# A change to a kernel

A Trainium2 kernel in raw Bass for eight cores. Each change is traced through the code before it is run; then its result is given, and at the end why.

## The inputs

From the reference program:

~~~python
D_MODEL = 1024
BATCH = 8
SEQ = 2048
DEPTH = 4
DEC_BATCH = 32
DEC_SEQ = 4
PAST_LEN = 16384
PAGE_SIZE = 128
N_A_LAYERS = DEPTH // 2
N_B_LAYERS = DEPTH - N_A_LAYERS
POOL_WINDOWS = (2, 4, 8, 16)
N_POOL_GROUPS = len(POOL_WINDOWS)
POOL_WIDTH = D_MODEL
POOL_GROUP = POOL_WIDTH // N_POOL_GROUPS
POOL_BUF = max(POOL_WINDOWS) - 1
MLA_HEADS = 8
QK_NOPE = 128
QK_ROPE = 64
V_HEAD = 128
KV_RANK = 256
Q_RANK = 384
MLA_WIDTH = MLA_HEADS * V_HEAD
MLA_SCALE = (QK_NOPE + QK_ROPE) ** -0.5
ROPE_THETA = 10000.0
Q_BLOCK = 128
MEM_TOKENS = 256
MEM_HEADS = 4
MEM_HEAD_DIM = 128
MEM_WIDTH = MEM_HEADS * MEM_HEAD_DIM
MEM_SCALE = MEM_HEAD_DIM ** -0.5
IN_A = 2 * POOL_WIDTH + 2 * MEM_WIDTH
IN_B = Q_RANK + MLA_WIDTH + 2 * MEM_WIDTH
OUT_W = POOL_WIDTH + MEM_WIDTH
EPS = 1e-6
def setup_inputs(seed: int = 0) -> dict:
    key = jax.random.key(seed)
    ks = jax.random.split(key, 32)
    f32 = jnp.float32
    def nrm(k, shape, scale=1.0):
        return jax.random.normal(k, shape, f32) * scale
    def gain(k, shape):
        return 1.0 + 0.02 * jax.random.normal(k, shape, f32)
    n_pages = PAST_LEN // PAGE_SIZE
    n_used = DEC_BATCH * n_pages
    n_pool = n_used + max(1, n_used // 4)
    page_table = jax.random.permutation(ks[7], n_pool)[:n_used].reshape(DEC_BATCH, n_pages).astype(jnp.int32)
    return {
        'x_prompt': nrm(ks[0], (BATCH, SEQ, D_MODEL)),
        'x_sample': nrm(ks[1], (DEC_BATCH, DEC_SEQ, D_MODEL)),
        'state_pool': nrm(ks[2], (N_A_LAYERS, DEC_BATCH, POOL_BUF, POOL_WIDTH)),
        'cache_ckv': nrm(ks[3], (n_pool, PAGE_SIZE, KV_RANK)),
        'cache_krope': nrm(ks[4], (n_pool, PAGE_SIZE, QK_ROPE)),
        'cache_mem_k': nrm(ks[5], (DEPTH, DEC_BATCH, MEM_TOKENS, MEM_HEADS, MEM_HEAD_DIM)),
        'cache_mem_v': nrm(ks[6], (DEPTH, DEC_BATCH, MEM_TOKENS, MEM_HEADS, MEM_HEAD_DIM)),
        'page_table': page_table,
        'mem_prompt': nrm(ks[8], (BATCH, MEM_TOKENS, D_MODEL)),
        'g_norm': gain(ks[9], (DEPTH, D_MODEL)),
        'w_in_a': nrm(ks[10], (N_A_LAYERS, D_MODEL, IN_A), D_MODEL ** -0.5),
        'w_pool_grp': nrm(ks[11], (N_A_LAYERS, N_POOL_GROUPS, POOL_GROUP, POOL_GROUP), POOL_GROUP ** -0.5),
        'pool_scale': gain(ks[12], (N_A_LAYERS, POOL_WIDTH)),
        'w_in_b': nrm(ks[13], (N_B_LAYERS, D_MODEL, IN_B), D_MODEL ** -0.5),
        'g_q_latent': gain(ks[14], (N_B_LAYERS, Q_RANK)),
        'w_q_up': nrm(ks[15], (N_B_LAYERS, Q_RANK, MLA_HEADS * (QK_NOPE + QK_ROPE)), Q_RANK ** -0.5),
        'g_kv_in': gain(ks[16], (D_MODEL,)),
        'w_kv_down': nrm(ks[17], (D_MODEL, KV_RANK + QK_ROPE), D_MODEL ** -0.5),
        'g_kv_latent': gain(ks[18], (KV_RANK,)),
        'w_k_up': nrm(ks[19], (KV_RANK, MLA_HEADS, QK_NOPE), KV_RANK ** -0.5),
        'w_v_up': nrm(ks[20], (KV_RANK, MLA_HEADS, V_HEAD), KV_RANK ** -0.5),
        'g_mem': gain(ks[21], (DEPTH, D_MODEL)),
        'w_mem_k': nrm(ks[22], (DEPTH, D_MODEL, MEM_WIDTH), D_MODEL ** -0.5),
        'w_mem_v': nrm(ks[23], (DEPTH, D_MODEL, MEM_WIDTH), D_MODEL ** -0.5),
        'w_out': nrm(ks[24], (DEPTH, OUT_W, D_MODEL), OUT_W ** -0.5),
        'g_final': gain(ks[25], (D_MODEL,)),
    }
~~~

## The kernel

This version passes the check below. Parts that the changes do not touch are left out, as marked.

~~~python
import numpy as np
from contextlib import ExitStack
import concourse.bass as bass
import concourse.mybir as mybir
from concourse.bass_utils import run_bass_kernel_spmd
F32 = mybir.dt.float32
BF16 = mybir.dt.bfloat16
I32 = mybir.dt.int32
AF = mybir.ActivationFunctionType
ALU = mybir.AluOpType
AX = mybir.AxisListType
NCORES = 8
D = 1024
SEQ = 2048
HALF = 1024
NSB = 4
NST = 4
NS = NSB * NST
NH = HALF + NS
NPG = 128
EPS = 1e-6
MEM_SCALE = 128 ** -0.5
MLA_SCALE = 192 ** -0.5
POOL_W = (2, 4, 8, 16)
CACHE_ROWS = 5120 * 128
G_NORM, G_KV, G_MEM, G_PS, G_Q = 0, 32, 40, 72, 88
WB = 2688
ENGINES = ('pe', 'act', 'dve', 'pool', 'sp')
class Count:
# ... lines 30 to 37 left out
    def mark(self, name, *events):
        step = 1 if name in ENGINES else 16
        self.val[name] = self.val.get(name, 0) + step
        for ev in events:
            self.at[ev] = (name, self.val[name])
        return self.handle(name), step
    def due(self, eng, *events):
        need = {}
        if self.table is not None:
            for ev in events:
                name, v = self.table[ev]
                need[name] = max(need.get(name, 0), v)
        return self.fresh(eng, need)
    def own(self, eng):
        return self.fresh(eng, {eng: self.val[eng]} if self.val.get(eng) else {})
# ... lines 53 to 65 left out
        self.name, self.n, self.prev = name, n, prev
    def full(self, by=''):
        return ('full', self.name, self.n, by)
    def free(self, by):
        return ('free', self.name, self.n, by)
class Plan:
# ... lines 72 to 74 left out
    def put(self, kind, *args):
        self.steps.append((kind, args))
    def take(self, name, *by):
        n = self.uses.get(name, 0)
        prev = tuple(('free', name, n - 1, e) for e in self.by[name]) if n else ()
        self.uses[name] = n + 1
        self.by[name] = by
        return Hold(name, n, prev)
    def next(self, name, n):
        v = self.turn.get(name, 0) % n
        self.turn[name] = (v + 1) % n
        return v
    def bank(self, *by):
        return self.take(self.next('sbank', self.width), *by)
    def slot(self, name, n, *by):
        i = self.next(name, n)
        return i, self.take('%s%d' % (name, i), *by)
def chunks(hf):
    c = [(0, 512), (512, 512)]
    if hf == 1:
        c.append((HALF, NS))
    return c
def schedule():
# ... lines 98 to 104 stand in the diff
    for mt in range(2):
        T = P.take('tok%d' % mt, 'dve')
        P.put('mem_norm', mt, T)
# ... lines 108 to 110 left out
    for l in range(4):
        MN = P.take('memn', 'pe')
        P.put('mem_gain', l, MN)
        for which in range(2):
# ... lines 115 to 125 left out
        for (c0, n) in chunks(hf):
            P.put('norm', hf, c0, n, X, RS, P.bank('act'), [sqs() for _ in range(8)])
    def make_h(hf, gcol, X, RS, first=True):
        H = {}
        for (c0, n) in chunks(hf):
            if first:
                P.put('n_inv', c0, n, RS)
            H[c0] = P.take('h%d' % c0, 'pe')
            P.put('make_h', hf, c0, n, gcol, X, RS, H[c0])
        return H
    def mem_gen(hf, l, H, M):
        for h in range(4):
            s, W = P.slot('wm', 2, 'pe')
            P.put('m_w', l, h, s, W)
            for (c0, n) in chunks(hf):
                samp = n == NS
                Q = None if samp else P.take('qm', 'pe')
                P.put('m_q', hf, l, h, c0, n, s, W, H[c0], P.bank('act'), Q)
                yield
                G = None if samp else P.take('sgm', 'dve')
# ... lines 146 to 149 left out
                PT = []
                for mt in range(2):
                    PT.append(P.take('ptm%d' % mt, 'pe'))
                    P.put('m_s', l, h, mt, P.bank('act'), Q, PT[mt])
                    yield
                MN = P.take('mnat', 'pe')
                P.put('m_o', l, h, P.bank('dve'), P.bank('dve'), PT, MN)
# ... lines 157 to 171 stand in the diff
        P.width = 4
        todo = []
        def square():
            c0, n, kc = todo.pop(0)
            P.put('nsq', hf, l, c0, n, kc, RS, BN[c0], *sqs())
        for dp in range(4):
            s, W = P.slot('wsl', 2, 'pe')
# ... lines 179 to 189 left out
        P.width = 7
# ... lines 191 to 199 left out
    def layer_a(hf, l, X, RS):
        if l == 0:
            RS = P.take('rstd', 'dve')
            norm_rstd(hf, X, RS)
        H = make_h(hf, G_NORM + l * 8, X, RS)
        M = {c0: P.take('mix%d' % c0, 'pe') for (c0, n) in chunks(hf)}
        mg = mem_gen(hf, l, H, M)
        T = [P.take('tok%d' % i, 'st') for i in range(2)] if hf else None
        for g in range(4):
# ... lines 209 to 211 left out
            U = P.take('uext', 'dve', 'pe') if hf else P.take('uext', 'dve')
            G = P.take('sg', 'dve')
            C = P.take('usc', 'pe') if hf else None
            P.put('a_halo', hf, l, g, U)
            for (c0, n) in chunks(hf):
                for oc in range(2):
# ... lines 218 to 230 stand in the diff
                    next(mg, None)
                    next(mg, None)
                    if c0 == oc == 0:
                        move_page('stg')
        if hf:
            P.put('a_pst_out', l, T)
# ... lines 237 to 247 stand in the diff
            KB[t] = P.take('krb', 'pe')
            P.put('kv', hf, t, s, W, H[(t // 4) * 512], P.bank('act', 'dve'), i, KT, P.take('sq0', 'act'),
                  P.take('sm1', 'dve'), KB[t])
            if t:
                P.put('kv_tp', hf, t - 1, KB[t - 1], P.take(7, 'dve'))
        P.put('kv_tp', hf, t, KB[t], P.take(7, 'dve'))
    def samples(Q, OT):
        G = {}
        def gather(k):
            if k < NPG // 2:
                G[k] = P.slot('pgs', 2, 'pe')
                P.put('s_g', k, *G[k])
# ... lines 260 to 274 stand in the diff
        P.put('s_end', P.take('ols', 'pe'), P.take(7, 'dve'), OT)
        yield
    def layer_b(hf, j, X, RS):
        l = 2 + j
        H = make_h(hf, G_NORM + l * 8, X, RS, j == 1)
        P.width = 3
        M = {c0: P.take('mix%d' % c0, 'pe') for (c0, n) in chunks(hf)}
        s, W = P.slot('wsl', 2, 'pe')
        P.put('cq_w', j, s, W)
        CQ = P.take('cqn', 'pe')
        for (c0, n) in chunks(hf):
            P.put('cq', j, c0, n, s, W, H[c0], [P.take(i, 'act', 'dve') for i in range(3)], P.take(3, 'act'),
                  [sqs() for _ in range(3)], P.take('rden', 'dve'), CQ)
        mg = mem_gen(hf, l, H, M)
        Q = P.take('Qs', 'pe') if hf else None
        SG = P.take('sgs', 'dve') if hf else None
        OT = P.take('olTs', 'pe') if hf else None
        sg = tail = None
        count = 0
# ... lines 294 to 299 left out
        for ip, heads in enumerate(passes):
            if hf and ip == 1:
                sg = samples(Q, OT)
            for h, cl in enumerate(heads):
                s, W = P.slot('wsl', 2, 'pe')
                P.put('b_w', j, h, s, W)
                for (c0, n) in cl:
# ... lines 307 to 311 left out
                    GB = SG if samp else P.slot('sgB', 2, 'dve')[1]
# ... lines 313 to 322 left out
                    O = [P.take(i, 'dve') for i in (3, 4, 5, 6)]
                    pt = {}
                    def score(i):
                        pt[i] = P.slot('pT', 3, 'pe')
# ... lines 327 to 341 stand in the diff
                    ON = P.take('onat', 'pe')
                    P.put('b_norm', O, ON)
                    tail = (h, c0, n, s, W, P.take('ol', 'pe'), GB, M[c0])
        P.put('b_tp', ON, P.take(7, 'dve'), tail[5])
        P.put('b_out', *tail, P.bank('dve'))
        for _ in mg:
            pass
        if hf:
            for _ in sg:
                pass
# ... lines 352 to 374 stand in the diff
        P.put('gfin', hf)
        YT = {}
# ... lines 377 to 384 stand in the diff
    def __init__(self, nc, es):
        def din(name, shape, dt=F32):
# ... lines 387 to 389 left out
        self.x_d = din("x", [128, 8, SEQ]); self.xs_d = din("xs", [128, 8, NS]); self.sp_d = din("sp", [2, NSB * 15, D])
# ... lines 391 to 393 left out
        self.cmk_d = din("cmk", [4, NSB, 128, 1024]); self.cmv_d = din("cmv", [4, NSB, 128, 1024])
# ... lines 395 to 411 left out
        def sb(name, shape, dt, stack=es):
            return stack.enter_context(nc.sbuf_tensor('s_' + name, list(shape), dt))
        self.xT = sb("xT", [128, 8, NH], F32)
        self.hT = sb("hT", [128, 8, NH], BF16)
        self.mixT = sb("mixT", [128, 12, NH], BF16)
# ... lines 417 to 420 left out
        self.sqb = sb("sqb", [128, 2, 512], BF16)
        self.wsl = sb("wsl", [128, 2, 4096], BF16)
        self.wg2 = sb("wg2", [128, 2, 512], BF16)
# ... lines 424 to 431 stand in the diff
        self.rden = sb("rden", [128, 512], F32); self.tsb = sb("tsb", [128, 512], F32)
        self.identf = sb("identf", [128, 128], F32); self.identb = sb("identb", [128, 128], BF16)
        self.onesb = sb("onesb", [128, 128], BF16); self.tri = sb("tri", [128, 128], BF16); self.mask4 = sb("mask4", [128, 4], BF16)
# ... lines 435 to 440 stand in the diff
        with ExitStack() as st:
            self.ptb = sb("ptb", [128, NSB * NPG], I32, st)
# ... lines 443 to 472 left out
                self.ytok = sb("ytok", [128, 2, 1024], F32, s2)
                self.glat = sb("glat", [128, 256], F32, s2); self.cosks = sb("cosks", [4, 32], F32, s2); self.sinks = sb("sinks", [4, 32], F32, s2)
            self.pgb = sb("pgb", [128, 16, 576], BF16, st)
        self.psF = es.enter_context(nc.psum_tensor("psF", [128, 7, 512], F32))
# ... lines 477 to 481 left out
    def ps(self, B):
        return self.psF[:, B.name, :]
    def w512(self, s):
# ... lines 485 to 490 stand in the diff
        return self.wsl[:, s, 0:2560].rearrange("p (k n) -> p k n", n=320)
    def wout(self, s):
        return self.wsl[:, s, 0:3072].rearrange("p (k n) -> p k n", n=256)
    def wgrp(self, s):
        return self.wg2[:, s, :].rearrange("p (k n) -> p k n", n=256)
    def wq(self, s):
        return self.wsl[:, s, 0:1152].rearrange("p (k n) -> p k n", n=384)
# ... lines 498 to 505 left out
    def bt(self, ap, t):
        return ap.rearrange("p (b t) -> p b t", t=t)
SB_ = 1039
def pe_program(pe, C, m, steps):
    for k, a in steps:
# ... lines 511 to 534 left out
        elif k == 'norm':
            hf, c0, n, X, RS, B, sq = a
# ... lines 537 to 540 left out
        elif k == 'nsq':
            hf, l, c0, n, kc, RS, B, i, SQ = a
            for s in C.due('pe', SQ.full(), *B.prev): pe.wait_ge(*s)
            pe.matmul(m.ps(B)[:, 0:n], m.onesb[:], m.sqb[:, i, 0:n], start=kc == 0, stop=kc == 7).then_inc(*C.mark('pe', SQ.free('pe'), B.full()))
        elif k == 'a_u' or k == 'a_g':
            hf, l, g, oc, c0, n, s_, W, H, B = a[:10]
# ... lines 547 to 559 left out
        elif k == 'a_mix':
            hf, l, g, oc, c0, n, s_, W, PL, B, G, M = a
# ... lines 562 to 574 left out
        elif k == 'm_s':
            l, h, mt, B, Q, PT = a
# ... lines 577 to 579 left out
        elif k == 'm_o':
            l, h, B, Bd, PT, MN = a
            for s in C.due('pe', PT[0].full(), PT[1].full(), ('mv', l), 'onecols', *B.prev): pe.wait_ge(*s)
            for t in range(4):
# ... lines 584 to 586 left out
                for mt in range(2):
                    ins = pe.matmul(o, m.pTm[:, mt, t * 128:(t + 1) * 128], m.mv_all[:, l, mt, h, :], start=mt == 0, stop=mt == 1)
                if t == 1:
                    ins.then_inc(*C.mark('pe', B.full()))
            ins.then_inc(*C.mark('pe', Bd.full(), PT[0].free('pe'), PT[1].free('pe')))
        elif k == 'm_t':
            h, c0, n, PB, MN, G, M = a
            for s in C.due('pe', MN.full(), *PB.prev): pe.wait_ge(*s)
# ... lines 595 to 614 stand in the diff
            w = m.wout(s_)
            for kc in range(12):
                ins = pe.matmul(m.ps(B)[:, 0:n], w[:, kc, dcc * 128:(dcc + 1) * 128], m.mixT[:, kc, c0:c0 + n], start=kc == 0, stop=kc == 11)
            ins.then_inc(*C.mark('pe', B.full(), W.free('pe'), M.free('pe')))
        elif k == 'kv':
            hf, t, s_, W, H, B, i, KT, SQ, SM, KB = a
            n = 128 if t < 8 else NST
            cols = slice(t * 128, t * 128 + 128) if t < 8 else slice(HALF + (t - 8) * 4, HALF + (t - 7) * 4)
# ... lines 623 to 685 left out
        elif k == 'b_tp':
            ON, PB, OL = a
# ... lines 688 to 721 left out
        elif k == 's_tp':
            g, G, P, PB, PT = a
# ... lines 724 to 730 left out
        elif k == 's_pv':
            g, i, G, PT, O = a
            for s in C.due('pe', PT.full(), *O.prev): pe.wait_ge(*s)
            if G is not None:
# ... lines 735 to 738 left out
                ins.then_inc(*C.mark('pe', O.full(), PT.free('pe'), G.free('pe')))
            else:
                for b in range(NSB):
                    ins = pe.matmul(m.ps(O)[b * 32:b * 32 + 32, 0:256], m.pST[0:4, b * 32:b * 32 + 32], m.cnat_n[0:4, b, 1:257], start=True, stop=True)
                ins.then_inc(*C.mark('pe', O.full(), PT.free('pe')))
        elif k == 's_end':
            OS, PB, OT = a
# ... lines 746 to 749 left out
        elif k == 'sv':
# ... lines 751 to 753 left out
            for h in range(8):
                for cc in range(2):
                    ins = pe.matmul(m.ps(B)[:, h * NS:(h + 1) * NS], w[:, cc, h * 128:(h + 1) * 128], m.olTs[:, cc, :, h, :], start=cc == 0, stop=cc == 1)
            ins.then_inc(*C.mark('pe', B.full(), W.free('pe'), OT.free('pe')))
        elif k == 'final':
# ... lines 759 to 768 stand in the diff
        if k == 'phase':
            for s in C.due('act', *[('end', a[0], e) for e in C.names], *a[1:]): act.wait_ge(*s)
            C.reached('act', ('end', a[0], 'act'))
        elif k == 'mem_norm':
            mt, T = a
            for s in C.due('act', T.full()): act.wait_ge(*s)
            act.activation(out=m.memb[:, mt, :], in_=m.memtok[:, mt, :], func=AF.Square, bias=0.0, scale=1.0,
                           accum_out=m.small[:, mt:mt + 1]).then_inc(*C.mark('act'))
            for s in C.own('act'): act.wait_ge(*s)
            act.activation(out=m.small[:, 2 + mt:3 + mt], in_=m.small[:, mt:mt + 1], func=AF.Sqrt, scale=1.0 / D,
                           bias=EPS).then_inc(*C.mark('act', ('memrt', mt)))
# ... lines 780 to 788 left out
        elif k == 'norm':
            hf, c0, n, X, RS, B, sq = a
            for kc in range(8):
                for s in C.due('act', *X[c0], *sq[kc][1].prev): act.wait_ge(*s)
                act.activation(out=m.sqb[:, sq[kc][0], 0:n], in_=m.xT[:, kc, c0:c0 + n], func=AF.Square, bias=0.0,
                               scale=1.0).then_inc(*C.mark('act', sq[kc][1].full()))
# ... lines 795 to 797 left out
        elif k == 'nsq':
            hf, l, c0, n, kc, RS, B, i, SQ = a
            for s in C.due('act', ('x', hf, l, c0, kc), *SQ.prev): act.wait_ge(*s)
            act.activation(out=m.sqb[:, i, 0:n], in_=m.xT[:, kc, c0:c0 + n], func=AF.Square, bias=0.0,
                           scale=1.0).then_inc(*C.mark('act', SQ.full()))
# ... lines 803 to 806 left out
        elif k == 'a_u':
            hf, l, g, oc, c0, n, s_, W, H, B, U, Cs = a
            for s in C.due('act', B.full(), *U.prev): act.wait_ge(*s)
            if n == NS:
                act.copy(out=m.bt(m.uext[:, oc, SB_:SB_ + 76], 19)[:, :, 15:19], in_=m.bt(m.ps(B)[:, 0:NS], 4)).then_inc(
                    *C.mark('act', B.free('act'), U.full('act')))
            else:
                act.copy(out=m.uext[:, oc, 15 + c0:15 + c0 + n], in_=m.ps(B)[:, 0:n]).then_inc(*C.mark('act', B.free('act'), U.full('act')))
        elif k == 'a_g':
            hf, l, g, oc, c0, n, s_, W, H, B, G, ti, TH = a
            for s in C.due('act', B.full(), *TH.prev): act.wait_ge(*s)
            act.activation(out=m.th[:, ti, 0:n], in_=m.ps(B)[:, 0:n], func=AF.Tanh, bias=0.0, scale=0.5).then_inc(*C.mark('act', TH.full()))
        elif k == 'm_q':
            hf, l, h, c0, n, s_, W, H, B, Q = a
            if n == NS:
                for s in C.due('act', B.full(), *([('qmTsx', l - 1)] if l else [])): act.wait_ge(*s)
                act.copy(out=m.qmTs[:, h, :], in_=m.ps(B)[:, 0:n]).then_inc(*C.mark('act', B.free('act'), ('qmTs', l)))
# ... lines 824 to 826 left out
        elif k == 'm_g':
            hf, l, h, c0, n, s_, W, H, B, G, ti, TH = a
            for s in C.due('act', B.full(), *TH.prev): act.wait_ge(*s)
            act.activation(out=m.th[:, ti, 0:n], in_=m.ps(B)[:, 0:n], func=AF.Tanh, bias=0.0, scale=0.5).then_inc(*C.mark('act', TH.full()))
        elif k == 'm_s':
            l, h, mt, B, Q, PT = a
# ... lines 833 to 843 stand in the diff
            for s in C.due('act', B.full(), *SQ.prev, *SM.prev): act.wait_ge(*s)
            act.activation(out=m.sqb[0:n, 0, 0:256], in_=m.ps(B)[0:n, 0:256], func=AF.Square, bias=0.0, scale=1.0,
                           accum_out=m.small[0:n, 0:1]).then_inc(*C.mark('act', B.free('act'), SQ.free('act')))
            for s in C.own('act'): act.wait_ge(*s)
            act.activation(out=m.small[0:n, 1:2], in_=m.small[0:n, 0:1], func=AF.Sqrt, scale=1.0 / 256, bias=EPS).then_inc(
                *C.mark('act', SM.full()))
        elif k == 'cq':
            j, c0, n, s_, W, H, Bs, B3, sq, RD, CQ = a
            for cc in range(3):
                for s in C.due('act', Bs[cc].full(), *sq[cc][1].prev): act.wait_ge(*s)
                act.activation(out=m.sqb[:, sq[cc][0], 0:n], in_=m.ps(Bs[cc])[:, 0:n], func=AF.Square, bias=0.0, scale=1.0).then_inc(
                    *C.mark('act', sq[cc][1].full(), Bs[cc].free('act')))
            for s in C.due('act', B3.full(), *RD.prev): act.wait_ge(*s)
            act.activation(out=m.rden[:, 0:n], in_=m.ps(B3)[:, 0:n], func=AF.Sqrt, scale=1.0 / 384, bias=EPS).then_inc(
                *C.mark('act', B3.free('act'), RD.full()))
        elif k == 'b_q':
# ... lines 860 to 862 left out
            for cc in range(2):
                for s in C.due('act', Bs[3 + cc].full(), *QL.prev): act.wait_ge(*s)
                if n == NS:
                    act.copy(out=m.QLs[:, cc, :, h, :], in_=m.bt(m.ps(Bs[3 + cc])[:, 0:NS], 4)).then_inc(
# ... lines 867 to 870 left out
            act.activation(out=m.th[:, ti, 0:n], in_=m.ps(Bs[5])[:, 0:n], func=AF.Tanh, bias=0.0, scale=0.5).then_inc(*C.mark('act', TH.full()))
        elif k == 'b_s':
# ... lines 873 to 875 left out
            act.activation(out=m.pT[:, p, cs:512], in_=m.ps(B)[:, cs:512], func=AF.Exp, bias=0.0, scale=MLA_SCALE).then_inc(
                *C.mark('act', B.free('act'), P.full('act'), *([] if r >= 0 else [P.full()])))
        elif k == 's_s':
# ... lines 879 to 882 left out
            act.activation(out=m.pS[:, 0:n], in_=m.ps(B)[:, 0:n], func=AF.Exp, bias=m.stat[:, 4 + c:5 + c], scale=MLA_SCALE,
                           accum_out=m.stat[:, 12 + c:13 + c]).then_inc(*C.mark('act', B.free('act'), P.full()))
            act.activation(out=m.stat[:, 8 + c:9 + c], in_=m.stat[:, d:d + 1], func=AF.Exp, bias=m.stat[:, 4 + c:5 + c],
                           scale=MLA_SCALE).then_inc(*C.mark('act', ('salpha', P.n)))
        elif k == 'final':
# ... lines 888 to 894 stand in the diff
                *C.mark('act', SM.full()))
def dve_program(dve, C, m, steps):
    def tt(out, x, y, op, *events):
        dve.tensor_tensor(out=out, in0=x, in1=y, op=op).then_inc(*C.mark('dve', *events))
    def stt(out, x, s, y, op0, op1, *events):
        dve.scalar_tensor_tensor(out=out, in0=x, scalar=s, in1=y, op0=op0, op1=op1).then_inc(*C.mark('dve', *events))
    def copy(out, x, *events):
        dve.tensor_copy(out=out, in_=x).then_inc(*C.mark('dve', *events))
    for k, a in steps:
        if k == 'const':
            dve.memset(m.onesb[:], 1.0).then_inc(*C.mark('dve', 'ones'))
            dve.memset(m.cnat_n[:], 1.0).then_inc(*C.mark('dve'))
            for s in C.due('dve', ('const', 'h')): dve.wait_ge(*s)
            dve.tensor_scalar(out=m.gfm[:, G_PS:G_PS + 16], in0=m.gfm[:, G_PS:G_PS + 16], scalar1=0.5, scalar2=None,
                              op0=ALU.mult).then_inc(*C.mark('dve'))
# ... lines 910 to 940 left out
        elif k == 'n_inv':
            c0, n, RS = a
            for s in C.due('dve', RS.full(c0)): dve.wait_ge(*s)
            dve.reciprocal(out=m.rstd[:, c0:c0 + n], in_=m.rstd[:, c0:c0 + n]).then_inc(*C.mark('dve', RS.full(('inv', c0))))
        elif k == 'make_h':
            hf, c0, n, gcol, X, RS, H = a
# ... lines 947 to 960 left out
        elif k == 'a_u':
            hf, l, g, oc, c0, n, s_, W, H, B, U, Cs = a
# ... lines 963 to 965 left out
        elif k == 'a_g':
            hf, l, g, oc, c0, n, s_, W, H, B, G, ti, TH = a
# ... lines 968 to 983 left out
        elif k == 'a_pool':
# ... lines 985 to 989 left out
            for oc in range(2):
# ... lines 991 to 1002 left out
                if hf == 0:
                    tt(m.tfix[:, 0:16], res[:, 15:31], m.rc[:, g, :], ALU.mult)
                    for s in C.own('dve'): dve.wait_ge(*s)
# ... lines 1006 to 1009 left out
        elif k == 'a_mix':
            hf, l, g, oc, c0, n, s_, W, PL, B, G, M = a
# ... lines 1012 to 1015 left out
        elif k == 'm_o':
            l, h, B, Bd, PT, MN = a
            for q, b in ((0, B), (1, Bd)):
                o = m.ps(b)[:, 0:258].rearrange("p (t n) -> p t n", n=129)
                for s in C.due('dve', b.full(), *MN.prev): dve.wait_ge(*s)
                for s in C.own('dve'): dve.wait_ge(*s)
                dve.reciprocal(out=m.rsum[:, 4 + 2 * q:6 + 2 * q].rearrange("p (t n) -> p t n", n=1), in_=o[:, :, 128:129]).then_inc(*C.mark('dve'))
                for s in C.own('dve'): dve.wait_ge(*s)
                for t in range(2):
                    dve.tensor_scalar(out=m.mnat[:, 2 * q + t, :], in0=o[:, t, 0:128], scalar1=m.rsum[:, 4 + 2 * q + t:5 + 2 * q + t], scalar2=None,
                                      op0=ALU.mult).then_inc(*C.mark('dve', b.free('dve'), MN.full()))
        elif k == 'm_t':
# ... lines 1028 to 1043 stand in the diff
            dc = dp * 2 + dcc
            tt(m.xT[:, dc, c0:c0 + n], m.xT[:, dc, c0:c0 + n], m.ps(B)[:, 0:n], ALU.add, B.free('dve'), ('x', hf, l, c0), ('x', hf, l, c0, dc))
        elif k == 'b_const':
# ... lines 1047 to 1049 left out
        elif k == 'kv':
# ... lines 1051 to 1057 left out
            dve.reciprocal(out=m.small[0:n, 2:3], in_=m.small[0:n, 1:2]).then_inc(*C.mark('dve', SM.free('dve')))
            for s in C.due('dve', ('rope', hf), *KT.prev): dve.wait_ge(*s)
            for s in C.own('dve'): dve.wait_ge(*s)
# ... lines 1061 to 1095 left out
        elif k == 'b_q':
# ... lines 1097 to 1112 left out
            sg = m.sgs[:, h, :] if n == NS else m.sgB[:, int(GB.name[3:]), 0:n]
# ... lines 1114 to 1120 left out
        elif k == 'b_norm':
            O, ON = a
# ... lines 1123 to 1129 left out
        elif k == 'b_tp':
            ON, PB, OL = a
# ... lines 1132 to 1154 left out
        elif k == 's_tp':
            g, G, P, PB, PT = a
# ... lines 1157 to 1164 left out
        elif k == 's_pv':
            g, i, G, PT, O = a
            c = g % 4
            for s in C.due('dve', O.full()): dve.wait_ge(*s)
            for s in C.own('dve'): dve.wait_ge(*s)
            stt(m.oacc[:], m.oacc[:], m.stat[:, 8 + c:9 + c], m.ps(O)[:, 0:256], ALU.mult, ALU.add, O.free('dve'))
        elif k == 's_end':
            OS, PB, OT = a
            for s in C.own('dve'): dve.wait_ge(*s)
            dve.reciprocal(out=m.stat[:, 24:25], in_=m.stat[:, 16:17]).then_inc(*C.mark('dve'))
            for s in C.due('dve', *OS.prev): dve.wait_ge(*s)
            for s in C.own('dve'): dve.wait_ge(*s)
            dve.tensor_scalar(out=m.ols[:], in0=m.oacc[:], scalar1=m.stat[:, 24:25], scalar2=None, op0=ALU.mult).then_inc(*C.mark('dve', OS.full()))
            for s in C.due('dve', PB.full(), *OT.prev): dve.wait_ge(*s)
            copy(m.olTs[:].rearrange("p c b h t -> p c (b h t)"), m.psB[:, 0:256].rearrange("p (c n) -> p c n", n=128), PB.free('dve'), OT.full())
        elif k == 'sv':
            s_, W, B, SG, M, OT = a
            for s in C.due('dve', B.full(), SG.full(), *M.prev): dve.wait_ge(*s)
            stt(m.mixT[:, 0:8, HALF:NH], m.ps(B)[:, 0:8 * NS].rearrange("p (h t) -> p h t", t=NS), 0.5, m.sgs[:], ALU.mult, ALU.mult,
               B.free('dve'), SG.free('dve'), M.full())
        elif k == 'final':
# ... lines 1186 to 1195 stand in the diff
        if k == 'const':
            pool.dma_start(out=m.identb[:], in_=m.identf_d[:]).then_inc(*C.mark('cast_const'))
            pool.dma_start(out=m.tri[:], in_=m.tri_d[:]).then_inc(*C.mark('cast_const'))
# ... lines 1199 to 1201 left out
        elif k == 'mem_w':
            l, which, s_, W = a
            for s in C.due('pool', *W.prev): pool.wait_ge(*s)
            pool.dma_start(out=m.wsl[:, s_, :], in_=(m.wmv_d if which else m.wmk_d)[l]).then_inc(*C.mark(W.name, W.full()))
        elif k == 'a_w':
            l, g, s_, W, s2, W2 = a
            for s in C.due('pool', *W.prev): pool.wait_ge(*s)
            pool.dma_start(out=m.wsl[:, s_, :], in_=m.wa_d[l, g]).then_inc(*C.mark(W.name, W.full()))
            for s in C.due('pool', *W2.prev): pool.wait_ge(*s)
            pool.dma_start(out=m.wg2[:, s2, :], in_=m.wgrp_d[l, g]).then_inc(*C.mark(W2.name, W2.full()))
        elif k == 'm_w':
# ... lines 1213 to 1224 stand in the diff
            pool.dma_start(out=m.wsl[:, s_, 0:3072], in_=m.wout_d[l, dp]).then_inc(*C.mark(W.name, W.full()))
        elif k == 'kv_w':
            s_, W = a
            for s in C.due('pool', *W.prev): pool.wait_ge(*s)
            pool.dma_start(out=m.wsl[:, s_, 0:2560], in_=m.wkv_d[:, :]).then_inc(*C.mark(W.name, W.full()))
        elif k == 'cq_w':
            j, s_, W = a
            for s in C.due('pool', *W.prev): pool.wait_ge(*s)
            pool.dma_start(out=m.wsl[:, s_, 0:3072], in_=m.wcq_d[j]).then_inc(*C.mark(W.name, W.full()))
        elif k == 'b_w':
            j, h, s_, W = a
            for s in C.due('pool', *W.prev): pool.wait_ge(*s)
            pool.dma_start(out=m.wsl[:, s_, 0:WB], in_=m.wb_d[j, h]).then_inc(*C.mark(W.name, W.full()))
# ... lines 1238 to 1244 left out
        elif k == 'sv_w':
            s_, W = a
            for s in C.due('pool', *W.prev): pool.wait_ge(*s)
            pool.dma_start(out=m.wsl[:, s_, 0:2048], in_=m.wv_d[:, :]).then_inc(*C.mark(W.name, W.full()))
def sp_program(sp, C, m, steps):
    for k, a in steps:
        if k == 'const':
            sp.dma_start(out=m.identf[:], in_=m.identf_d[:]).then_inc(*C.mark('const'))
            sp.dma_start(out=m.gfm[:], in_=m.gfm_d[:]).then_inc(*C.mark('const'))
            sp.dma_start(out=m.iop[:], in_=m.iop_d[:]).then_inc(*C.mark('const'))
            sp.dma_start(out=m.ptb[:], in_=m.pt_d[0:1, :].to_broadcast([128, NSB * NPG])).then_inc(*C.mark('const', ('const', 'h')))
# ... lines 1256 to 1264 left out
        elif k == 'mem_o':
            l, which, mt, s_, W, MN, B, T = a
            for s in C.due('sp', T.full()): sp.wait_ge(*s)
# ... lines 1268 to 1274 stand in the diff
            sp.dma_start(out=m.sprevT[:].rearrange("p a b c -> p (a b c)"), in_=m.spT_d[:, :]).then_inc(*C.mark('sprev', 'sprevT'))
        elif k == 'rc':
# ... lines 1277 to 1284 left out
        elif k == 'b_const':
# ... lines 1286 to 1292 left out
            sp.dma_start(out=m.cosq[:, 0:ncol], in_=m.cosq_d[:, hf * HALF:hf * HALF + ncol]).then_inc(*C.mark('rope'))
            sp.dma_start(out=m.sinq[:, 0:ncol], in_=m.sinq_d[:, hf * HALF:hf * HALF + ncol]).then_inc(*C.mark('rope', ('rope', hf)))
# ... lines 1295 to 1315 left out
        elif k == 'final':
            hf, t, X, i, T, B4, B5, S0, S1, SM = a
# ... lines 1318 to 1328 left out
    C = Count(nc, es, table)
# ... lines 1330 to 1337 left out
def build():
    _, table = write_program(None)
    nc, _ = write_program(table)
# ... lines 1341 to 1359 left out
    return dict(identf=np.eye(128, dtype=np.float32), tri=tri, mask4=mask4, cosq=np.concatenate([cosq, cosq], 0), sinq=np.concatenate([sinq, sinq], 0), cosk=cosk, sink=sink,
                cosks=cosks, sinks=sinks, rc=rc, iop=np.arange(128, dtype=np.float32)[:, None].copy())
def kernel(x_prompt, x_sample, state_pool, cache_ckv, cache_krope, cache_mem_k, cache_mem_v,
# ... lines 1363 to 1393 left out
    wm = np.stack([np.stack([rows(np.concatenate([w[:, q + h * 128:q + h * 128 + 128], w[:, g + h * 128:g + h * 128 + 128]], 1), 256)
# ... lines 1395 to 1433 left out
~~~

## The check

Each version is built for the chip and then run in the instruction-level simulator with its race detector on. The run must end, and the outputs must be finite and agree with the reference within bounds. A version can fail by a data race, a semaphore race, a deadlock, NaN or inf, wrong values, a read of memory that it has not written, or a refusal by the build. The simulator fills memory that was never written with NaN and refuses most reads of bytes that still belong to an earlier tile.

## Change 1, to the kernel above

~~~diff
--- before.py
+++ after.py
@@ -98,7 +98,6 @@
     P = Plan()
     sqs = lambda: P.slot('sq', 2, 'pe')
     P.put('const')
-    X0 = {c0: (('ldx', 0, c0),) for (c0, n) in chunks(0)}
     for (c0, n) in chunks(0):
         P.put('ldx', 0, c0, n)
     P.put('phase', 'setup')
@@ -157,15 +156,13 @@
                 yield
                 P.put('m_t', h, c0, n, P.take(7, 'dve'), MN, G, M[c0])
                 yield
-    def mem_samp(hf, l, M):
-        if hf == 0:
-            return
-        for b in range(NSB):
-            V = P.take('mvs', 'pe')
-            K = P.take('mkTs', 'pe')
-            P.put('ms_ld', l, b, K, V)
-            for h in range(4):
-                P.put('ms', l, b, h, P.bank('act'), P.take('ptm0', 'pe'), P.take(4, 'dve'), P.take(5, 'dve'), V, K, M[HALF])
+        for b in range(NSB if hf else 0):
+            s, W = P.slot('wm', 2, 'pe')
+            PT = P.take('ptm0', 'pe')
+            P.put('ms_s', l, b, s, W, P.bank('act'), PT)
+            yield
+            P.put('ms_o', l, b, s, W, PT, P.bank('dve'), M[HALF])
+            yield
     def w_out(hf, l, M, X):
         RS = P.take('rstd', 'dve') if l < 3 else None
         BN = {c0: P.take(4 + c0 // 512, 'act') for (c0, n) in chunks(hf)} if l < 3 else None
@@ -218,13 +215,16 @@
                     B = P.bank('act', 'dve') if n == NS else P.bank('act')
                     P.put('a_u', hf, l, g, oc, c0, n, s, W, H[c0], B, U, C)
                     P.put('a_g', hf, l, g, oc, c0, n, s, W, H[c0], P.bank('dve'), G, *P.slot('th', 2, 'dve'))
-                    next(mg, None)
+                    if oc == 0:
+                        next(mg, None)
                     if n != NS:
                         move_page('stg')
             if hf:
                 P.put('a_pst', l, g, U, C, P.bank('dve'), T)
             PL = P.take('pooled', 'pe')
             P.put('a_pool', hf, l, g, U, PL)
+            for _ in range(4):
+                next(mg, None)
             for (c0, n) in chunks(hf):
                 for oc in range(2):
                     P.put('a_mix', hf, l, g, oc, c0, n, s2, W2, PL, P.bank('dve'), G, M[c0])
@@ -237,11 +237,8 @@
             stored[:] = [T[0].free('st'), T[1].free('st')]
         for _ in mg:
             pass
-        mem_samp(hf, l, M)
         return w_out(hf, l, M, X)
-    def kv_phase(hf, H):
-        s, W = P.slot('wsl', 2, 'pe')
-        P.put('kv_w', s, W)
+    def kv_phase(hf, H, s, W):
         KB = {}
         for t in range(8 + (NSB if hf else 0)):
             i, KT = P.slot('kvt', 2, 'st', 'dve')
@@ -260,15 +257,17 @@
         P.put('s_init')
         gather(0)
         gather(1)
-        yield
         for k in range(NPG // 2 + 1):
             i, S = G.get(k, (0, None))
+            yield 'first'
             PS = P.take('pS', 'pe')
             P.put('s_s', k, i, S, P.bank('dve', 'act'), PS, Q)
             yield
+            yield 'last'
             PT = P.take('pST', 'pe')
             P.put('s_tp', k, S, PS, P.take(7, 'dve'), PT)
             yield
+            yield 'middle'
             P.put('s_pv', k, i, S, PT, P.bank('dve'))
             gather(k + 2)
             yield
@@ -327,15 +326,20 @@
                         P.put('b_s', i, i - (nb - 4), P.bank('act'), *pt[i], QR, QL)
                     score(0)
                     for i in range(nb):
+                        where = next(sg, None) if sg is not None else None
+                        if where == 'first':
+                            next(sg)
                         if i + 1 < nb:
                             score(i + 1)
-                        if sg is not None:
-                            next(sg, None)
+                        if where == 'middle':
+                            next(sg)
                         P.put('b_pv', i, nb, *pt[i], O)
+                        if where == 'last':
+                            next(sg)
                         if i == 0 and tail:
                             P.put('b_out', *tail, P.bank('dve'))
                         count += 1
-                        if count % (4 if ip else 2) == 0:
+                        if count % (3 if ip else 2) == 0:
                             next(mg, None)
                         if hf == 0 and count % 4 == 1:
                             move_page('stb')
@@ -352,23 +356,21 @@
             s, W = P.slot('wsl', 2, 'pe')
             P.put('sv_w', s, W)
             P.put('sv', s, W, P.bank('dve'), SG, M[HALF], OT)
-        mem_samp(hf, l, M)
         return w_out(hf, l, M, X)
-    def load_x(hf):
-        for (c0, n) in chunks(hf):
-            P.put('ldx', hf, c0, n)
-        return {c0: (('ldx', hf, c0),) for (c0, n) in chunks(hf)}
     for hf in range(2):
-        X = load_x(1) if hf else X0
+        X = {c0: (('ldx', hf, c0),) for (c0, n) in chunks(hf)}
         if hf:
+            P.put('ldx', 1, HALF, NS)
             P.put('sprev')
         P.put('rc', hf)
         RS = None
         for l in range(2):
             X, RS = layer_a(hf, l, X, RS)
+        KW = P.slot('wsl', 2, 'pe')
+        P.put('kv_w', *KW)
         P.put('phase', 'a%d' % hf, *stored, *[T.free('st') for i, T in stages['stg'][-2:]])
         P.put('b_const', hf)
-        kv_phase(hf, make_h(hf, G_KV, X, RS))
+        kv_phase(hf, make_h(hf, G_KV, X, RS), *KW)
         for j in range(2):
             X, RS = layer_b(hf, j, X, RS)
         P.put('phase', 'l%d' % hf, *[T.free('st') for i, T in stages['stb'][-2:]])
@@ -377,8 +379,11 @@
         for t in range(9 if hf else 8):
             i, T = P.slot('tok', 2, 'st')
             YT[i] = T
-            P.put('final', hf, t, X, i, T, P.take(4, 'act', 'dve'), P.take(5, 'act', 'dve'), P.take('sq0', 'act'), P.take('sq1', 'act'),
-                  P.take('sm1', 'dve'))
+            q0 = 4 - t % 2 * 2
+            B4, B5 = P.take(q0, 'act', 'dve'), P.take(q0 + 1, 'act', 'dve')
+            P.put('final', hf, t, X, i, T, B4, B5, P.take('sq0', 'act'), P.take('sq1', 'act'), P.take('sm1', 'dve'))
+            if hf == 0 and t in (3, 7):
+                P.put('ldx', 1, t // 4 * 512, 512, B5.full())
         P.put('phase', 'b%d' % hf, YT[0].free('st'), YT[1].free('st'))
     return P.steps
 class Mem:
@@ -424,8 +429,6 @@
         self.wmem = sb("wmem", [128, 2, 2048], BF16)
         self.mkT_all = sb("mkT_all", [128, 4, 4, 256], BF16)
         self.mv_all = sb("mv_all", [128, 4, 2, 4, 129], BF16)
-        self.mkTs = sb("mkTs", [128, 4, 256], BF16)
-        self.mvs = sb("mvs", [128, 2, 512], BF16)
         self.qmT = sb("qmT", [128, 512], BF16); self.sgm = sb("sgm", [128, 512], BF16); self.th = sb("th", [128, 2, 512], F32)
         self.qmTs = sb("qmTs", [128, 4, NS], BF16); self.sgms = sb("sgms", [128, 4, NS], BF16)
         self.pTm = sb("pTm", [128, 2, 512], BF16); self.mnat = sb("mnat", [128, 4, 128], BF16); self.rsum = sb("rsum", [128, 8], F32)
@@ -435,6 +438,7 @@
         self.gfm = sb("gfm", [128, 96], F32)
         self.halo = sb("halo", [128, 2, 8, 15], F32)
         self.small = sb("small", [128, 8], F32)
+        self.rms = sb("rms", [128, 32], F32)
         self.idx = sb("idx", [128, NSB * NPG], I32); self.iop = sb("iop", [128, 1], F32)
         self.ckvT_n = sb("ckvT_n", [128, 2, NSB, NST], BF16); self.krT_n = sb("krT_n", [64, NSB, NST], BF16)
         self.cnat_n = sb("cnat_n", [4, NSB, 257], BF16)
@@ -485,6 +489,10 @@
         return self.wsl[:, s, :].rearrange("p (k n) -> p k n", n=512)
     def wmk(self, s):
         return self.wmem[:, s, :].rearrange("p (k n) -> p k n", n=256)
+    def mkTs(self, s):
+        return self.wmem[:, s, 0:1024].rearrange("p (h k) -> p h k", k=256)
+    def mvs(self, s):
+        return self.wmem[:, s, 1024:2048].rearrange("p (t n) -> p t n", n=512)
     def wcq(self, s):
         return self.wsl[:, s, 0:3072].rearrange("p (k n) -> p k n", n=384)
     def wkv(self, s):
@@ -595,20 +603,22 @@
             for t in range(4):
                 ins = pe.transpose(m.psB[:, t * 128:(t + 1) * 128], m.mnat[:, t, :], m.identb[:])
             ins.then_inc(*C.mark('pe', PB.full(), MN.free('pe')))
-        elif k == 'ms':
-            l, b, h, B, P, B4, B5, V, K, M = a
-            for s in C.due('pe', K.full(), ('qmTs', l), *B.prev): pe.wait_ge(*s)
+        elif k == 'ms_s':
+            l, b, s_, W, B, PT = a
+            for s in C.due('pe', W.full(), ('qmTs', l), *B.prev): pe.wait_ge(*s)
             for mt in range(2):
-                ins = pe.matmul(m.ps(B)[:, mt * 4:(mt + 1) * 4], m.mkTs[:, h, mt * 128:(mt + 1) * 128], m.qmTs[:, h, b * 4:(b + 1) * 4], start=True, stop=True)
-            ins.then_inc(*C.mark('pe', B.full(), K.free('pe')))
-            for s in C.due('pe', P.full(), V.full(), *B4.prev): pe.wait_ge(*s)
+                for h in range(4):
+                    ins = pe.matmul(m.ps(B)[:, mt * 16 + h * 4:mt * 16 + h * 4 + 4], m.mkTs(s_)[:, h, mt * 128:(mt + 1) * 128], m.qmTs[:, h, b * 4:(b + 1) * 4], start=True, stop=True)
+            ins.then_inc(*C.mark('pe', B.full()))
+        elif k == 'ms_o':
+            l, b, s_, W, PT, B, M = a
+            for s in C.due('pe', PT.full(), *B.prev): pe.wait_ge(*s)
+            for h in range(4):
+                for mt in range(2):
+                    pe.matmul(m.ps(B)[:, h * 4:h * 4 + 4], m.mvs(s_)[:, mt, h * 128:(h + 1) * 128], m.pTm[:, 0, mt * 16 + h * 4:mt * 16 + h * 4 + 4], start=mt == 0, stop=mt == 1)
             for mt in range(2):
-                ins = pe.matmul(m.ps(B4)[:, 0:4], m.mvs[:, mt, h * 128:(h + 1) * 128], m.pTm[:, 0, mt * 4:(mt + 1) * 4], start=mt == 0, stop=mt == 1)
-            ins.then_inc(*C.mark('pe', B4.full(), V.free('pe')))
-            for s in C.due('pe', *B5.prev): pe.wait_ge(*s)
-            for mt in range(2):
-                ins = pe.matmul(m.ps(B5)[:, 0:4], m.onesb[:], m.pTm[:, 0, mt * 4:(mt + 1) * 4], start=mt == 0, stop=mt == 1)
-            ins.then_inc(*C.mark('pe', B5.full(), P.free('pe')))
+                ins = pe.matmul(m.ps(B)[:, 16:32], m.onesb[:], m.pTm[:, 0, mt * 16:(mt + 1) * 16], start=mt == 0, stop=mt == 1)
+            ins.then_inc(*C.mark('pe', B.full(), W.free('pe'), PT.free('pe')))
         elif k == 'wo':
             hf, l, dp, dcc, c0, n, s_, W, M, B = a
             for s in C.due('pe', W.full(), M.full(), *B.prev): pe.wait_ge(*s)
@@ -759,10 +769,10 @@
             hf, t, X, i, T, B4, B5, S0, S1, SM = a
             n = 128 if t < 8 else NS
             cols = slice(t * 128, t * 128 + 128) if t < 8 else slice(HALF, NH)
-            for q, B in ((0, B4), (1, B5)):
+            for q, B in enumerate((B4, B5)):
                 for s in C.due('pe', *X[t // 4 * 512], *B.prev): pe.wait_ge(*s)
                 for k4 in range(4):
-                    ins = pe.transpose(m.psF[0:n, 4 + q, k4 * 128:(k4 + 1) * 128], m.xT[:, q * 4 + k4, cols], m.identf[:])
+                    ins = pe.transpose(m.ps(B)[0:n, k4 * 128:(k4 + 1) * 128], m.xT[:, q * 4 + k4, cols], m.identf[:])
                 ins.then_inc(*C.mark('pe', B.full()))
 def act_program(act, C, m, steps):
     for k, a in steps:
@@ -833,11 +843,11 @@
             for s in C.due('act', B.full(), *PT.prev): act.wait_ge(*s)
             act.activation(out=m.pTm[:, mt, :], in_=m.ps(B), func=AF.Exp, bias=0.0, scale=MEM_SCALE).then_inc(
                 *C.mark('act', B.free('act'), PT.full()))
-        elif k == 'ms':
-            l, b, h, B, P, B4, B5, V, K, M = a
-            for s in C.due('act', B.full(), *P.prev): act.wait_ge(*s)
-            act.activation(out=m.pTm[:, 0, 0:8], in_=m.ps(B)[:, 0:8], func=AF.Exp, bias=0.0, scale=MEM_SCALE).then_inc(
-                *C.mark('act', B.free('act'), P.full()))
+        elif k == 'ms_s':
+            l, b, s_, W, B, PT = a
+            for s in C.due('act', B.full(), *PT.prev): act.wait_ge(*s)
+            act.activation(out=m.pTm[:, 0, 0:32], in_=m.ps(B)[:, 0:32], func=AF.Exp, bias=0.0, scale=MEM_SCALE).then_inc(
+                *C.mark('act', B.free('act'), PT.full()))
         elif k == 'kv':
             hf, t, s_, W, H, B, i, KT, SQ, SM, KB = a
             n = 128 if t < 8 else NST
@@ -888,7 +898,7 @@
             hf, t, X, i, T, B4, B5, S0, S1, SM = a
             n = 128 if t < 8 else NS
             for s in C.due('act', B4.full(), B5.full(), *S0.prev, *S1.prev, *SM.prev): act.wait_ge(*s)
-            act.activation(out=m.sqb[0:n, :, 0:512], in_=m.psF[0:n, 4:6, :], func=AF.Square, bias=0.0, scale=1.0,
+            act.activation(out=m.sqb[0:n, :, 0:512], in_=m.psF[0:n, B4.name:B4.name + 2, :], func=AF.Square, bias=0.0, scale=1.0,
                            accum_out=m.small[0:n, 0:1]).then_inc(*C.mark('act', B4.free('act'), B5.free('act'), S0.free('act'), S1.free('act')))
             for s in C.own('act'): act.wait_ge(*s)
             act.activation(out=m.small[0:n, 1:2], in_=m.small[0:n, 0:1], func=AF.Sqrt, scale=1.0 / D, bias=EPS).then_inc(
@@ -1028,16 +1038,16 @@
             h, c0, n, PB, MN, G, M = a
             for s in C.due('dve', PB.full(), G.full(), *M.prev): dve.wait_ge(*s)
             stt(m.mixT[:, 8 + h, c0:c0 + n], m.psB[:, 0:512], 0.5, m.sgm[:], ALU.mult, ALU.mult, PB.free('dve'), G.free('dve'), M.full())
-        elif k == 'ms':
-            l, b, h, B, P, B4, B5, V, K, M = a
-            for s in C.due('dve', B5.full(), ('sgms', l), *M.prev): dve.wait_ge(*s)
-            for s in C.own('dve'): dve.wait_ge(*s)
-            dve.reciprocal(out=m.rden[:, 0:4], in_=m.ps(B5)[:, 0:4]).then_inc(*C.mark('dve', B5.free('dve')))
-            for s in C.own('dve'): dve.wait_ge(*s)
-            stt(m.tsb[:, 0:4], m.rden[:, 0:4], 0.5, m.sgms[:, h, b * 4:(b + 1) * 4], ALU.mult, ALU.mult)
-            for s in C.due('dve', B4.full()): dve.wait_ge(*s)
-            for s in C.own('dve'): dve.wait_ge(*s)
-            tt(m.mixT[:, 8 + h, HALF + b * 4:HALF + (b + 1) * 4], m.ps(B4)[:, 0:4], m.tsb[:, 0:4], ALU.mult, B4.free('dve'), M.full(), ('qmTsx', l))
+        elif k == 'ms_o':
+            l, b, s_, W, PT, B, M = a
+            for s in C.due('dve', B.full(), ('sgms', l), *M.prev): dve.wait_ge(*s)
+            for s in C.own('dve'): dve.wait_ge(*s)
+            dve.reciprocal(out=m.rms[:, 0:16], in_=m.ps(B)[:, 16:32]).then_inc(*C.mark('dve'))
+            for s in C.own('dve'): dve.wait_ge(*s)
+            stt(m.rms[:, 16:32].rearrange("p (h t) -> p h t", t=4), m.bt(m.rms[:, 0:16], 4), 0.5, m.sgms[:, :, b * 4:(b + 1) * 4], ALU.mult, ALU.mult)
+            for s in C.own('dve'): dve.wait_ge(*s)
+            tt(m.mixT[:, 8:12, HALF + b * 4:HALF + (b + 1) * 4], m.bt(m.ps(B)[:, 0:16], 4), m.bt(m.rms[:, 16:32], 4), ALU.mult,
+               B.free('dve'), M.full(), ('qmTsx', l))
         elif k == 'wo':
             hf, l, dp, dcc, c0, n, s_, W, M, B = a
             for s in C.due('dve', B.full()): dve.wait_ge(*s)
@@ -1186,10 +1196,11 @@
             hf, t, X, i, T, B4, B5, S0, S1, SM = a
             n = 128 if t < 8 else NS
             for s in C.due('dve', SM.full()): dve.wait_ge(*s)
+            for s in C.own('dve'): dve.wait_ge(*s)
             dve.reciprocal(out=m.small[0:n, 2:3], in_=m.small[0:n, 1:2]).then_inc(*C.mark('dve', SM.free('dve')))
             for s in C.due('dve', B4.full(), B5.full(), ('gfin', hf), *T.prev): dve.wait_ge(*s)
             for s in C.own('dve'): dve.wait_ge(*s)
-            stt(m.ytok[0:n, i, :].rearrange("p (a b) -> p a b", b=512), m.psF[0:n, 4:6, :], m.small[0:n, 2:3],
+            stt(m.ytok[0:n, i, :].rearrange("p (a b) -> p a b", b=512), m.psF[0:n, B4.name:B4.name + 2, :], m.small[0:n, 2:3],
                 m.gfin[0:n, :].rearrange("p (a b) -> p a b", b=512), ALU.mult, ALU.mult, B4.free('dve'), B5.free('dve'), T.full())
 def pool_program(pool, C, m, steps):
     for k, a in steps:
@@ -1213,12 +1224,11 @@
             l, h, s_, W = a
             for s in C.due('pool', *W.prev): pool.wait_ge(*s)
             pool.dma_start(out=m.wmem[:, s_, :], in_=m.wm_d[l, h]).then_inc(*C.mark(W.name, W.full()))
-        elif k == 'ms_ld':
-            l, b, K, V = a
-            for s in C.due('pool', *K.prev): pool.wait_ge(*s)
-            pool.dma_start(out=m.mkTs[:].rearrange("p a b -> p (a b)"), in_=m.cmk_d[l, b]).then_inc(*C.mark('mkTs', K.full()))
-            for s in C.due('pool', *V.prev): pool.wait_ge(*s)
-            pool.dma_start(out=m.mvs[:].rearrange("p a b -> p (a b)"), in_=m.cmv_d[l, b]).then_inc(*C.mark('mvs', V.full()))
+        elif k == 'ms_s':
+            l, b, s_, W, B, PT = a
+            for s in C.due('pool', *W.prev): pool.wait_ge(*s)
+            pool.dma_start(out=m.wmem[:, s_, 0:1024], in_=m.cmk_d[l, b]).then_inc(*C.mark(W.name, W.full()))
+            pool.dma_start(out=m.wmem[:, s_, 1024:2048], in_=m.cmv_d[l, b]).then_inc(*C.mark(W.name, W.full()))
         elif k == 'wo_w':
             l, dp, s_, W = a
             for s in C.due('pool', *W.prev): pool.wait_ge(*s)
@@ -1268,7 +1278,8 @@
             dst = (m.mvp_d if which else m.mkp_d)[l, mt * 128:(mt + 1) * 128, :]
             sp.dma_start(out=dst, in_=m.memtok[:, mt, 0:512]).then_inc(*C.mark(T.name, T.free('st')))
         elif k == 'ldx':
-            hf, c0, n = a
+            hf, c0, n = a[:3]
+            for s in C.due('sp', *a[3:]): sp.wait_ge(*s)
             src = m.xs_d[:, :, :] if n == NS else m.x_d[:, :, hf * HALF + c0:hf * HALF + c0 + n]
             sp.dma_start(out=m.xT[:, :, c0:c0 + n], in_=src).then_inc(*C.mark('x%d' % c0, ('ldx', hf, c0)))
         elif k == 'sprev':
~~~

### Trace

1. Hunks in order.
 - `X0` goes, and `X` is built per half.
 - `mem_samp` goes. Its work joins `mem_gen` as `ms_s`/`ms_o`, with slots `wm0/1`, `ptm0` and two rotating banks.
 - `layer_a` and `layer_b` change their `next(mg)` counts.
 - `kv_w` moves before the phase `a%d`, on a `wsl` slot.
 - `samples` gains labelled yields, and the loop of `layer_b` places `s_s`, `s_tp` and `s_pv` by them.
 - `final` alternates banks 4,5 and 2,3. Half 1's `ldx` for columns 0 and 512 is issued inside half 0's `final` loop.
 - Buffers `mkTs`, `mvs` become views of `wmem`; `rms` [128,32] fp32 is new.
 - PE, ACT, DVE, Pool and SP handlers follow.

2. Space: two bf16 buffers of 1024 elements per partition go (4096 bytes), and `rms` adds 128 bytes. The total shrinks.

3. Weight slot. Pool runs `m.wmem[:, s_, 0:1024]` from `cmk_d[l, b]`, then `1024:2048` from `cmv_d[l, b]`, each `[128, 1024]`. Both mark `W.name, W.full()`. `mark` overwrites `at[ev]`, so with wm0 at v the event ends at v+32. Can one DMA's partial completions meet the other's wait? The only wait is for the full v+32, and the next DMA on that semaphore waits `*W.prev`, PE's free. The Trainium skill warns that DMAs in flight sharing a semaphore can pass an early threshold; no such threshold is awaited here. The fp32 to bf16 cast is issued from Pool, which the skill allows.

4. Slot turns. In half 1, heads 0..3 take wm 0,1,0,1 and b=0..3 take 0,1,0,1. For b=0, `W.prev` is head 2's PE free. `ms_o` marks `W.free('pe')` after both views have been read, so b=2 cannot overwrite b=0. `ms_s` on PE waits `W.full()`, which covers both DMAs, so `ms_o` on the same PE stream needs no second wait.

5. `ms_s` layout. The output column is `mt*16+h*4`, so eight matmuls cover 0..31, keys on 128 partitions. `mkTs(s_)[:, h, mt*128:...]` splits 1024 as 4x256, as the old buffer did. ACT waits `B.full()` and `PT.prev`, then writes `pTm[:,0,0:32]`. The PE wait `('qmTs', l)` resolves to head 3's copy, emitted before the b loop, so it points backwards.

6. `ms_o` accumulation. For h=0, mt=0 starts columns 0:4 and mt=1 adds; then h=1 starts 4:8. Does a later start spoil an earlier sum? The skill says `first_mm` clears the bank's bits, not its data, and each group is closed before the next starts. Columns 16:32 form the last group. PE matmuls complete in order, so the increment on the final one covers all ten.

7. `ms_o` on DVE. The reciprocal reads columns 16:32 into `rms[0:16]`; an own wait follows; `stt` writes `rms[16:32]` as [4,4] against `sgms[:, :, b*4:...]`; another own wait; `tt` writes `mixT[:,8:12,...]`, [128,4,4]. Each `tt` has one PSUM input. The first own wait keeps b=1 from overwriting `rms` while b=0 reads it. Every byte of `rms` read is written first. The old dependence on `rden`/`tsb` goes with its block.

8. Reuse across layers. The next layer's copy into `qmTs` waits `('qmTsx', l-1)`, whose last mark is b=3's `tt`. That follows PE `ms_o` and hence PE `ms_s`. `M.full()` is overwritten to the last DVE mark; `for _ in mg: pass` drains the generator before `w_out` in both layers, as `mem_samp` used to precede it. Could a wait on it be reached before its last mark in program order? The reader `wo` comes after the drain.

9. Slots and deadlock. `P.take`/`P.bank` are followed by their `put` or held in list order, and every `prev` event belongs to an earlier step or to an earlier part of the same step. `PT` is held across a yield, but only `mem_gen` takes `ptm0`, sequentially. In `layer_b`, width 3 gives banks 0..2 while `O` holds 3..6, so the memory samples no longer touch banks 4 and 5 there. Extra `next(mg)` calls between `a_pool` and `a_mix` only insert whole steps.

10. Labelled yields. First trip: `next(sg)` runs `s_init`, gathers 0 and 1 and returns 'first'; the second `next` puts `s_s` 0. Trip two gets 'last'; after `b_pv`, `next` puts `s_tp` 0. Trip three gets 'middle'; `next` puts `s_pv` 0 and gather 2. Trip four returns to 'first' with k=1. The order `s_s, s_tp, s_pv` per k stays, so `stat` columns, `pS`, `pST` and the two `pgs` slots turn as before. Can an unguarded `next(sg)` raise StopIteration? Each label is followed by a bare yield. Last: k=64 uses `G.get` default, then `s_end`, and the drain loop completes any remainder.

11. `s_s` 0 now comes one trip earlier, at i=0 of pass 1's first head. `Qs` would have to be filled in pass 0; the lines building `passes` are left out. The old code put `s_s` 0 at i=1 of the same chunk, and no `b_q` stands between those trips in the printed loop, so the set of queries already put is the same.

12. `kv_w` early. `wsl` lives in the outer stack, so the phase's memory change does not touch it; Pool waits `W.prev` on `w_out`'s PE free. The slot is taken once and passed into `kv_phase` with `*KW`.

13. `final` banks. t=0 gives 4,5; t=1 gives 2,3; t=8 gives 4,5. PE writes `m.ps(B)`, and ACT and DVE read `B4.name:B4.name + 2`, matching. Each bank's previous reader is in `*B.prev`. With two bank pairs, can `small` be overtaken? ACT's next square waits `SM.prev`, the DVE reciprocal that read column 1; the DVE reciprocal now has an own wait before overwriting column 2, which the previous `stt` read. `sq0`/`sq1` and `tok` remain held.

14. Early `ldx`. At t=3 the wait is bank 3's `B5.full()`, after all transposes of columns 0..511; at t=7, likewise for 512..1023. Does another engine still touch `xT`? DVE's `wo` adds precede PE through `X`; the `nsq` reads of ACT are for l<3, upstream of the phase `l0`. SP's wait is on PE's counter, earlier in the list. Half 1's X waits `('ldx', 1, c0)`; columns HALF are loaded at the start of half 1. Semaphore `x0` goes 16 to 32 only after its half-0 waits have been consumed upstream.

15. Weighing: the riskiest access is half 1's load overwriting `xT` while half 0 finishes; `B5.full()`, marked after the second bank's transposes, closes it. The shared `wm` semaphore is closed by its full count. The unseen lines leave a modest doubt, and the forecast is that the version passes.

Verdict before the run: it passes the check (chance of passing: 85 in 100).

### Result

The version passed the check.

## Why change 1 passed

A near version failed with a data race:

~~~text
RaceCondition: Single-core race (core 0)
WRITE(s_small) without proper synchronization with prior op READ(s_small) which is DVE instruction #1236, but this WRITE is only synchronized with DVE instructions through #1235.
Prior Instruction I-26117 : DVE TensorScalarPtr out=[dt.float32@s_ytok_set:[[2048, 128], [1, 1024]]] in=[dt.float32@psF_set+2048:[[3584, 128], [1, 1024]], dt.float32@s_small_set+2:[[8, 128], [1, 1]], dt.float32@s_gfin_set:[[1024, 128], [1, 1024]]] op0=AluOpType.mult reverse0=False op1=AluOpType.mult reverse1=False apply_transpose=False is_tensor_scalar_addr=False is_scalar_tensor_tensor=True is_tensor_tensor_scan=False negate_second_output=False  update:S[done_dve]++1
[cut]
~~~

From that version to this one:

~~~diff
--- before.py
+++ after.py
@@ -239,7 +239,5 @@
             pass
         return w_out(hf, l, M, X)
-    def kv_phase(hf, H):
-        s, W = P.slot('wsl', 2, 'pe')
-        P.put('kv_w', s, W)
+    def kv_phase(hf, H, s, W):
         KB = {}
         for t in range(8 + (NSB if hf else 0)):
@@ -369,7 +367,9 @@
         for l in range(2):
             X, RS = layer_a(hf, l, X, RS)
+        KW = P.slot('wsl', 2, 'pe')
+        P.put('kv_w', *KW)
         P.put('phase', 'a%d' % hf, *stored, *[T.free('st') for i, T in stages['stg'][-2:]])
         P.put('b_const', hf)
-        kv_phase(hf, make_h(hf, G_KV, X, RS))
+        kv_phase(hf, make_h(hf, G_KV, X, RS), *KW)
         for j in range(2):
             X, RS = layer_b(hf, j, X, RS)
@@ -1197,4 +1197,5 @@
             n = 128 if t < 8 else NS
             for s in C.due('dve', SM.full()): dve.wait_ge(*s)
+            for s in C.own('dve'): dve.wait_ge(*s)
             dve.reciprocal(out=m.small[0:n, 2:3], in_=m.small[0:n, 1:2]).then_inc(*C.mark('dve', SM.free('dve')))
             for s in C.due('dve', B4.full(), B5.full(), ('gfin', hf), *T.prev): dve.wait_ge(*s)
~~~

The easiest break was `m.small[0:n, 2:3]` in `final`. The `stt` of tile t reads it as its scalar, and the reciprocal of tile t+1 writes it again on the same engine.

In the old code both tiles took banks 4 and 5. The chain `stt` frees B4/B5, PE transposes, ACT squares, `SM.full()` then ordered the reciprocal behind the `stt`. With `q0 = 4 - t % 2 * 2`, tile t+1 uses the other bank pair, so that chain reaches only the `stt` of tile t-1. `SM.prev` does not help: `SM.free('dve')` is marked on the reciprocal, before the `stt`.

The added `for s in C.own('dve'): dve.wait_ge(*s)` in front of the reciprocal waits for every earlier DVE count, the `stt` included.

The near version has the alternating banks but not that line. Its message names a write of `s_small` against the read by DVE instruction #1236, synchronized only through #1235. The prior instruction writes `s_ytok`, reads `psF`, `s_small` column 2 and `s_gfin`: that is the `stt`. The `psF` offset 2048, over 512 per bank, is bank 4. The cut message does not print the writer; bank 4 with 128 partitions is an even tile below 8, and the next write of column 2 in the printed code is the following tile's reciprocal.

The other difference, `kv_w` put before the phase, has no part in that message.

The trace in hindsight. The forecast was right. Step 13 decided it: it asked whether `small` can be overtaken with two bank pairs and closed it with the own wait before column 2 is rewritten, which is the fault of the near version.

Step 11 is right at "The old code put `s_s` 0 at i=1 of the same chunk". The old bare `yield` after the gathers was returned at i=0, with `s_init`; the next `next(sg, None)` at i=1 put `s_s`, but after `score(i + 1)`. So that count stands.

Steps 8 and 14 rested partly on left-out lines (`wo` readers, ACT's and DVE's other reads of `xT`), and step 11 on the unprinted `passes`. The pass settles these for the detector; order on a chip was not run.

To carry over. When a change gives alternate tiles separate PSUM banks, check each single-copy scratch column still shared by the tiles: the old bank reuse may have been all that ordered its rewrite behind its last read, even on one engine.
